# A change to a kernel

A Trainium2 kernel in Tile. Each change is traced through the code before it is run; then its result is given, and at the end why.

## The inputs

From the reference program:

~~~python
D_MODEL = 1024
BATCH = 1
SEQ = 256
DEPTH = 1
HEAD_DIM = 64
N_HEADS = D_MODEL // HEAD_DIM
N_HEADS_SB = N_HEADS // 2
N_HEADS_DIL = N_HEADS - N_HEADS_SB
D_SB = N_HEADS_SB * HEAD_DIM
D_DIL = N_HEADS_DIL * HEAD_DIM
DIL_PATTERNS = ((128, 1), (512, 4), (2048, 16))
BLOCK = 128
N_BUCKETS = 32
MAX_DISTANCE = 2048
N_EXPERTS = 16
N_GROUPS = 4
EXPERTS_PER_GROUP = N_EXPERTS // N_GROUPS
TOP_K = 2
D_FF_EXPERT = 1024
ALPHA = (2.0 * DEPTH) ** 0.25
BETA = (8.0 * DEPTH) ** -0.25
LN_EPS = 1e-5
NEG_INF = -1e30
kernel_name = "hymba_style_sb_dilated_grouped_moe_deepnorm"
_drawn_inputs = setup_inputs
def setup_inputs(seed: int = 0) -> dict:
    key = jax.random.key(seed)
    ks = jax.random.split(key, 20)
    f32 = jnp.float32
    d = D_MODEL
    s_in = d ** -0.5
    nrm = lambda k, shape: jax.random.normal(k, shape, f32)
    x = nrm(ks[0], (BATCH, SEQ, d))
    def qkv_cols(k, width):
        kq, kk, kv = jax.random.split(k, 3)
        return [nrm(kq, (DEPTH, d, width)) * s_in,
                nrm(kk, (DEPTH, d, width)) * s_in,
                nrm(kv, (DEPTH, d, width)) * (s_in * BETA)]
    w_in = jnp.concatenate(qkv_cols(ks[1], D_SB) + qkv_cols(ks[2], D_DIL), axis=-1)
    g_sb = 1.0 + 0.05 * nrm(ks[3], (DEPTH, D_SB))
    g_dil = 1.0 + 0.05 * nrm(ks[4], (DEPTH, D_DIL))
    w_out = nrm(ks[5], (DEPTH, d, d)) * (s_in * BETA)
    ln1_g = 1.0 + 0.05 * nrm(ks[6], (DEPTH, d))
    ln1_b = 0.02 * nrm(ks[7], (DEPTH, d))
    ln2_g = 1.0 + 0.05 * nrm(ks[8], (DEPTH, d))
    ln2_b = 0.02 * nrm(ks[9], (DEPTH, d))
    rel_bias = 0.5 * nrm(ks[10], (N_BUCKETS, N_HEADS_DIL))
    w_router = nrm(ks[11], (d, N_EXPERTS)) * s_in
    b_router = 0.01 * nrm(ks[12], (N_EXPERTS,))
    w_gate = nrm(ks[13], (DEPTH, N_EXPERTS, d, D_FF_EXPERT)) * s_in
    w_up = nrm(ks[14], (DEPTH, N_EXPERTS, d, D_FF_EXPERT)) * (s_in * BETA)
    w_down = nrm(ks[15], (DEPTH, N_EXPERTS, D_FF_EXPERT, d)) * (D_FF_EXPERT ** -0.5 * BETA)
    return {"x": x, "w_in": w_in, "g_sb": g_sb, "g_dil": g_dil, "w_out": w_out,
            "ln1_g": ln1_g, "ln1_b": ln1_b, "ln2_g": ln2_g, "ln2_b": ln2_b,
            "rel_bias": rel_bias, "w_router": w_router, "b_router": b_router,
            "w_gate": w_gate, "w_up": w_up, "w_down": w_down}
def setup_inputs(seed=0):
    import zlib
    import numpy as np
    out = dict(_drawn_inputs(seed))
    spreads = {}
    factors = {'ln2_b': 2.858, 'b_router': 6.426, 'g_sb': 2.72}
    for name, (base, spread) in spreads.items():
        noise = np.random.default_rng([zlib.crc32(name.encode()), seed]).standard_normal(out[name].shape)
        drawn = base * np.exp(spread * noise) if base else spread * noise
        out[name] = __import__('jax').numpy.asarray(drawn.astype(out[name].dtype))
    for name, factor in factors.items():
        out[name] = (out[name] * factor).astype(out[name].dtype)
    return out
~~~

## The kernel

This version passes the check below.

~~~python
import math
from collections import defaultdict
from contextlib import ExitStack
from functools import partial
import numpy as np
import concourse.bass as bass
import concourse.tile as tile
from concourse import bacc, bass_utils, mybir
from concourse.bass import ds
from concourse._compat import with_exitstack
F32 = mybir.dt.float32
I32 = mybir.dt.int32
AF = mybir.ActivationFunctionType
ALU = mybir.AluOpType
AX = mybir.AxisListType
D = 1024
T = 256
NT = T // 128
DH = 64
HG = 8
NP = HG // 2
NB = 32
MAX_DIST = 2048
PATTERNS = ((128, 1), (512, 4), (2048, 16))
E = 16
GRP = 4
EPG = E // GRP
FF = 1024
CAP = 64
ALPHA = 2.0 ** 0.25
LN_EPS = 1e-5
RMS_EPS = 1e-6
NEG = -1e30
C_ID, C_IOTA, C_EPS, C_N = 0, 128, 192, 194
R_EL, R_GW, R_LT, R_N = 0, 64, 80, 208
A_BD, A_MASK, A_REL, A_N = 0, 128, 512, 896
def constants():
    i = np.arange(128)
    c = np.zeros((128, C_N), np.float32)
    c[:, C_ID:C_ID + 128] = np.eye(128)
    c[:, C_IOTA:C_IOTA + CAP] = np.arange(1, CAP + 1)[None, :]
    c[:, C_EPS] = RMS_EPS
    c[:, C_EPS + 1] = LN_EPS
    r = np.zeros((128, R_N), np.float32)
    e = np.arange(EPG)
    r[:, R_EL:R_EL + 64] = np.tile((e[None, :] < e[:, None]).reshape(-1), GRP)[None, :]
    r[:, R_GW:R_GW + E] = np.repeat(np.arange(GRP, 0, -1), EPG)[None, :]
    r[:, R_LT:R_LT + 128] = i[:, None] < i[None, :]
    a = np.zeros((128, A_N), np.float32)
    a[:, A_BD:A_BD + 128] = (i[:, None] // DH == i[None, :] // DH) / DH
    strict = np.where(i[None, :] < i[:, None], 0.0, NEG)
    a[:, A_MASK:A_MASK + 384] = np.concatenate([strict, np.zeros((128, 128)), strict], 1)
    rel = a[:, A_REL:]
    d = 255 - np.arange(384)
    dp = np.maximum(d, 0)
    exact = NB // 2
    large = exact + (np.log(np.maximum(dp, 1).astype(np.float32) / np.float32(exact))
                     / np.float32(math.log(MAX_DIST / exact)) * (NB - exact)).astype(np.int32)
    bucket = np.where(dp < exact, dp, np.minimum(large, NB - 1))
    rel[bucket, np.arange(384)] = 1.0
    n = sum(((d >= 0) & (d <= w) & (d % r_ == 0)).astype(np.int32) for w, r_ in PATTERNS)
    rel[NB] = np.where(n > 0, np.log(np.maximum(n, 1).astype(np.float64)), NEG)
    return c, r, a
EARLY = 18
LATE = 3
ONCE = 2
W_IN, W_OUT = 12, 4
ALONE, PAIRED = 2, 96
FIRST = 8
LATER = 40
CUT = 128
PIECES = ((4, 4, 4, 4, 4), (4, 4, 4, 4, 2))
LAG = 3
BANKS = {"mm": 3, "z": 2, "tr": 1, "om": 2}
SPARE = 6
@with_exitstack
def trunk(ctx: ExitStack, tc: tile.TileContext, x, w_in, g_sb, g_dil, w_out, ln1_g, ln1_b, ln2_g, ln2_b,
          rel_bias, w_router, b_router, w_gate, w_up, w_down, cst_d, rou_d, att_d, out):
    nc = tc.nc
    x, out = x[0], out[0]
    w_in, w_out = w_in[0], w_out[0]
    w_exp = [w_gate[0], w_up[0], w_down[0]]
    def pool(stack, name, bufs=1, **kw):
        return stack.enter_context(tc.tile_pool(name=name, bufs=bufs, reuse_waits="tile", **kw))
    base = pool(ctx, "base")
    dram = pool(ctx, "dram", space=bass.MemoryType.DRAM)
    ps = pool(ctx, "ps", space=bass.MemoryType.PSUM)
    def bank(name):
        return ps.tile([128, 512], F32, name=name, bufs=BANKS[name])
    def follow(i, after, reason):
        tc.add_manual_dep(i.ins, after.ins.name, mybir.DependencyInfo(mybir.DependencyClass.NoSync,
                                                                      mybir.DependencyReason.DATA), reason=reason)
    late = []
    def slot(i):
        p = base if i < EARLY or i == EARLY + LATE else late[0]
        return p.tile([128, 2, D], F32, name=f"s{i}")
    OT, YS = EARLY + LATE, EARLY + LATE + 1
    def load_win(i, col, parts=(4, 4), between={}):
        src = w_in[:, col:col + 512].rearrange("(j p) f -> p j f", j=8)
        halves = [slot(2 * i + h).rearrange("p a b -> p (a b)").rearrange("p (j f) -> p j f", j=4) for h in range(2)]
        j = 0
        for n in parts:
            if j in between:
                between[j]()
            nc.sync.dma_start(halves[j // 4][:, j % 4:j % 4 + n], src[:, j:j + n])
            j += n
        return lambda j: halves[j // 4][:, j % 4]
    def warm(p, a, n, after=None):
        for i in range(n):
            i = nc.tensor.matmul(p[:, 0:128], a, a, start=True, stop=True)
            if after:
                follow(i, after, "in the wait that comes next")
    xs = base.tile([128, NT, D], F32, name="xs")
    cst = base.tile([128, C_N], F32, name="cst")
    def load_x(t, c):
        nc.sync.dma_start(xs[:, t, c * 512:(c + 1) * 512], x[t * 128:(t + 1) * 128, c * 512:(c + 1) * 512])
    load_x(0, 0)
    nc.scalar.dma_start(cst, cst_d)
    nc.scalar.preload_act_table_set("natural_log_exp_and_others")
    c_vs = load_win(0, 1024, (1, 1, 2, 2, 2), {2: lambda: load_x(0, 1)})
    load_x(1, 0)
    load_x(1, 1)
    ident = cst[:, C_ID:C_ID + 128]
    iota = cst[:, C_IOTA:C_IOTA + CAP]
    eps_rms = cst[:, C_EPS:C_EPS + 1]
    eps_ln = cst[:, C_EPS + 1:C_EPS + 2]
    ln_col = base.tile([128, 2, 8], F32, name="ln_col")
    ln1 = base.tile([128, 2, D], F32, name="ln1")
    pos1 = base.tile([128, NT, E], F32, name="pos1")
    gate = base.tile([128, NT, E], F32, name="gate")
    gate_ov = base.tile([128, NT, E], F32, name="gate_ov")
    cnt_i = base.tile([128, E], I32, name="cnt_i")
    most_i = base.tile([128, 1], I32, name="most_i")
    def picked(pair, t):
        pick = late[0].tile([128, 2, CAP], F32, name=f"pick{t}", bufs=1)
        i = nc.vector.tensor_tensor(pick, iota[:, None, :].to_broadcast([128, 2, CAP]),
                                    pos1[:, t, 2 * pair:2 * pair + 2][:, :, None].to_broadcast([128, 2, CAP]),
                                    op=ALU.is_equal)
        if pair:
            follow(i, turned[-1], "the pair before has been gathered")
        return pick.rearrange("p a b -> p (a b)")
    def gather(xp, t):
        pick = picked(0, t)
        for j in range(8):
            nc.tensor.matmul(xp[j // 4][:, j % 4 * 128:(j % 4 + 1) * 128], xs[:, t, j::8], pick,
                             start=t == 0 and j % 4 == 0, stop=t == NT - 1 and j % 4 == 3, skip_group_check=True)
    def turned_back(dst, src, j):
        return nc.vector.tensor_scalar(dst, src, ln_col[:, 0, j:j + 1], ln_col[:, 1, j:j + 1],
                                       op0=ALU.mult, op1=ALU.add)
    turned = []
    def by_model():
        return late[0].tile([128, 8, 128], F32, name="xg", bufs=1)
    def gathered(xp):
        xg = by_model()
        for j in range(8):
            turned.append(turned_back(xg[:, j], xp[j // 4][:, j % 4 * 128:(j % 4 + 1) * 128], j))
        return xg
    seq = [(e, m, j) for e in range(E) for m in range(3) for j in range(8)]
    starts = [*range(0, ALONE, 2), *range(ALONE + 1, PAIRED, 2), *range(PAIRED, len(seq), 2)]
    todo = [seq[n:n + 1 if n == PAIRED - 1 else n + 2] for n in starts]
    todo[-16:] = todo[-12:-4] + [[(e, 2, 2 * q)] for q in range(4) for e in (E - 2, E - 1)]
    order, rest = [], []
    ring = {}
    def source(e, m):
        return w_exp[m][e].rearrange("(p j) f -> p j f", j=8)
    def load_columns(s, e, q):
        s = s.rearrange("p a b -> p (a b)").rearrange("p (j f) -> p j f", j=8)
        src = source(e, 2)[:, :, q * 256:(q + 1) * 256]
        def part(s, src, lo, hi, n):
            for j in range(0, 8, n):
                nc.sync.dma_start(s[:, j:j + n, lo:hi], src[:, j:j + n, lo:hi])
        split = 256 - CUT if q == 3 else 256
        part(s, src, 0, split, PIECES[e - E][q])
        if e == E - 2:
            rest.append((s, src))
        elif split < 256:
            part(*rest[-1], split, 256, PIECES[0][4])
            part(s, src, split, 256, PIECES[1][4])
        return s
    def load(g, i, s=None):
        s = slot(i) if s is None else s
        e, m, j = g[0]
        if e >= E - 2 and m == 2:
            ring[e, j // 2] = load_columns(s, e, j // 2)
            return
        if len(g) == 2 and g[1] == (e, m, j + 1):
            nc.sync.dma_start(s, source(e, m)[:, j:j + 2])
        else:
            for a, (e, m, j) in enumerate(g):
                nc.sync.dma_start(s[:, a], source(e, m)[:, j])
        for a, row in enumerate(g):
            ring[row] = s[:, a], i if a == len(g) - 1 else None
    def load_next(i):
        if todo:
            load(todo.pop(0), i)
        else:
            order.append(i)
    def taken(row, refill=True):
        i = ring.pop(row)[1]
        if refill and i is not None and i < EARLY + LATE:
            load_next(i)
        return i
    def widened(p, row, xg, i):
        w = ring[row][0].rearrange("p (q c r) -> p c q r", c=2, r=4)
        j = row[2]
        for c in range(2):
            nc.tensor.matmul(p[c * CAP:(c + 1) * CAP], xg[:, j, i * CAP:(i + 1) * CAP], w[:, c],
                             start=j == 0, stop=j == 7)
    def ln_rows(dst, g, b):
        for i, v in enumerate((g, b)):
            nc.gpsimd.dma_start(dst[0:1, i], v)
            nc.gpsimd.partition_broadcast(dst[:, i], dst[0:1, i])
    with ExitStack() as mix:
        p_o = pool(mix, "p_o", side="right")
        oT = slot(OT).rearrange("p a b -> p (a b)").rearrange("p (n t) -> p n t", n=2 * NP)
        rou = p_o.tile([128, R_N], F32, name="rou")
        wr = p_o.tile([128, 8, E], F32, name="wr")
        br = p_o.tile([128, E], F32, name="br")
        g_row = p_o.tile([3 * HG, 128], F32, name="g_row")
        gT = p_o.tile([128, 3 * HG], F32, name="gT")
        ones = p_o.tile([128, 128], F32, name="ones")
        nc.vector.memset(ones, 1.0)
        warm(bank("tr"), ones, 6)
        with ExitStack() as att:
            sb = pool(att, "p_x", side="right")
            wk = pool(att, "att", 2)
            xT = sb.tile([128, 8, T], F32, name="xT")
            ac = wk.tile([128, A_N], F32, name="ac", bufs=1)
            nc.sync.dma_start(ac, att_d)
            nc.sync.dma_start(g_row[0:4], g_sb.rearrange("o (t p) -> (o t) p", p=128))
            nc.sync.dma_start(g_row[4:8], g_dil.rearrange("o (t p) -> (o t) p", p=128))
            nc.sync.dma_start(g_row[8:16], ln1_g.rearrange("o (t p) -> (o t) p", p=128))
            nc.sync.dma_start(g_row[16:24], ln1_b.rearrange("o (t p) -> (o t) p", p=128))
            rb = wk.tile([128, HG], F32, name="rb", bufs=1)
            nc.gpsimd.memset(rb, 0.0)
            nc.gpsimd.memset(rb[32:33], 1.0)
            nc.sync.dma_start(rb[0:NB], rel_bias)
            c_qs, c_ks = [load_win(i, c) for i, c in ((1, 0), (2, 512))]
            nc.sync.dma_start(wr, w_router.rearrange("(j p) e -> p j e", p=128))
            nc.sync.dma_start(br, bass.AP(tensor=b_router.tensor, offset=b_router.offset, ap=[[0, 128], [1, E]]))
            nc.sync.dma_start(ln_col[:, 0], ln1_g.rearrange("o (p j) -> (o p) j", j=8))
            nc.sync.dma_start(ln_col[:, 1], ln1_b.rearrange("o (p j) -> (o p) j", j=8))
            nc.sync.dma_start(rou, rou_d)
            ln_rows(ln1, ln1_g, ln1_b)
            nc.vector.tensor_scalar(ln1[:, 1], ln1[:, 1], ALPHA, None, op0=ALU.mult)
            c_vd, c_qd, c_kd = [load_win(i, c) for i, c in ((3, 2560), (4, 1536), (5, 2048))]
            wo = []
            for k in range(W_OUT):
                s = slot(W_IN + k)
                nc.sync.dma_start(s, w_out[k * 256:(k + 1) * 256].rearrange("(k p) d -> p k d", p=128))
                wo.append(s)
            def turn_x(t, j4):
                p = bank("mm")
                for j in range(4):
                    d = (j4 * 4 + j) * 128
                    i = nc.tensor.transpose(p[:, j * 128:(j + 1) * 128], xs[:, t, d:d + 128], ident)
                if t == j4 == 0:
                    warm(bank("tr"), ones, 3, i)
                dst = xT[:, j4 * 4:j4 * 4 + 4, t * 128:(t + 1) * 128]
                nc.any.tensor_copy(dst, p.rearrange("p (j k) -> p j k", j=4))
            turns = {(0, 0): (0, 0), (0, 2): (0, 1), (0, 7): (1, 0), (1, 2): (1, 1)}
            def values(w):
                v = sb.tile([128, NT, 512], F32, name="vv", bufs=2)
                for t in range(NT):
                    p = bank("mm")
                    for j in range(8):
                        if w is c_vs and (t, j) in turns:
                            turn_x(*turns[t, j])
                        nc.tensor.matmul(p, xT[:, j, t * 128:(t + 1) * 128], w(j), start=j == 0, stop=j == 7)
                    nc.any.tensor_copy(v[:, t], p)
                return v
            def keyed(w, i, name, scale, back=False):
                p = bank("mm")
                for j in range(8):
                    nc.tensor.matmul(p[:, 0:T], w(j)[:, i * 128:(i + 1) * 128], xT[:, j], start=j == 0, stop=j == 7)
                r = wk.tile([128, T], F32, name=name)
                if scale:
                    src = p[:, 0:T].rearrange("p (t q) -> p t q", t=NT)
                    nc.scalar.activation(r.rearrange("p (t q) -> p t q", t=NT), src[:, :, ::-1] if back else src,
                                         AF.Copy, scale=DH ** -0.5)
                else:
                    nc.vector.tensor_copy(r, p[:, 0:T])
                return r
            def logits(q, k):
                zs = [bank("z")[:, 0:384] for hh in range(2)]
                for lo, hi, kn in ((0, 128, 128), (128, 384, 256)):
                    for hh in range(2):
                        r = slice(hh * DH, (hh + 1) * DH)
                        t = lo // 128
                        nc.tensor.matmul(zs[hh][:, lo:hi], q[r, t * 128:(t + 1) * 128], k[r, 0:kn],
                                         start=True, stop=True)
                return zs
            def transposed(a, back=False):
                p = bank("tr")[:, 0:384]
                for b in range(3):
                    nc.tensor.transpose(p[:, b * 128:(b + 1) * 128], a[:, b * 128:(b + 1) * 128], ident)
                r = wk.tile([128, 384], F32, name="aT")
                src = p.rearrange("p (b q) -> p b q", b=3)
                i = nc.scalar.copy(r.rearrange("p (b q) -> p b q", b=3), src[:, :, ::-1] if back else src)
                return r, i
            def stick(z):
                zm = wk.tile([128, 384], F32, name="zm")
                nc.vector.tensor_tensor(zm, z, ac[:, A_MASK:A_MASK + 384], op=ALU.add)
                l = wk.tile([128, 384], F32, name="l")
                nc.vector.scalar_tensor_tensor(l, zm, -1.0, zm, op0=ALU.mult, op1=ALU.min)
                nc.scalar.activation(l, l, AF.Exp)
                nc.scalar.activation(l, l, AF.Ln, bias=1.0)
                nc.vector.scalar_tensor_tensor(l, zm, 0.0, l, op0=ALU.max, op1=ALU.add)
                s = wk.tile([128, 384], F32, name="s")
                for lo, hi in ((0, 128), (128, 384)):
                    nc.vector.tensor_tensor_scan(s[:, lo:hi][:, ::-1], l[:, lo:hi][:, ::-1],
                                                 zero.to_broadcast([128, hi - lo]), 0.0, op0=ALU.add, op1=ALU.add)
                nc.vector.tensor_tensor(s, zm, s, op=ALU.subtract)
                nc.scalar.activation(s, s, AF.Exp)
                return transposed(s)
            vec_d = dram.tile([HG, 384], F32, name="vec_d")
            def bias_vector():
                pvec = bank("mm")
                nc.tensor.matmul(pvec[0:HG, 0:384], rb, ac[:, A_REL:A_REL + 384], start=True, stop=True)
                vec = wk.tile([HG, 384], F32, name="vec", bufs=1)
                nc.scalar.copy(vec, pvec[0:HG, 0:384])
                nc.gpsimd.dma_start(vec_d, vec)
                pg = bank("mm")
                nc.tensor.transpose(pg[:, 0:3 * HG], g_row, ident[0:3 * HG, 0:3 * HG])
                nc.vector.tensor_copy(gT, pg[:, 0:3 * HG])
            def bias(h):
                f = wk.tile([128, 256], F32, name="f")
                nc.gpsimd.dma_start(f, bass.AP(tensor=vec_d.tensor, offset=vec_d.offset + h * 384,
                                               ap=[[1, 128], [1, 256]]))
                return f
            def dilated(z, f):
                st = wk.tile([128, 6], F32, name="st")
                l = wk.tile([128, 384], F32, name="l")
                s = wk.tile([128, 384], F32, name="s")
                spans = ((0, 128), (128, 384))
                for t, (lo, hi) in enumerate(spans):
                    nc.vector.tensor_tensor_reduce(l[:, lo:hi], z[:, lo:hi], f[:, 256 - (hi - lo):], 1.0, -3e38,
                                                   ALU.add, ALU.max, st[:, t:t + 1])
                nc.vector.tensor_scalar(st[:, 0:2], st[:, 0:2], -1.0, None, op0=ALU.mult)
                for t, (lo, hi) in enumerate(spans):
                    nc.scalar.activation(s[:, lo:hi], l[:, lo:hi], AF.Exp, bias=st[:, t:t + 1],
                                         accum_out=st[:, 2 + t:3 + t])
                nc.vector.reciprocal(st[:, 4:6], st[:, 2:4])
                for t, (lo, hi) in enumerate(spans):
                    nc.vector.tensor_scalar(s[:, lo:hi], s[:, lo:hi], st[:, 4 + t:5 + t], None, op0=ALU.mult)
                return transposed(s, True)
            zero = wk.tile([128, 1], F32, name="zero", bufs=1)
            nc.gpsimd.memset(zero, 0.0)
            def group(w_q, w_k, w_v, dil):
                v = values(w_v)
                for i in range(NP):
                    if not dil and i == 0:
                        bias_vector()
                    q = keyed(w_q, i, "q", True, dil)
                    k = keyed(w_k, i, "k", False)
                    fs = [bias(2 * i + hh) for hh in range(2)] if dil else None
                    zs = logits(q, k)
                    o = bank("om")
                    heads = [dilated(zs[hh], fs[hh]) if dil else stick(zs[hh]) for hh in range(2)]
                    for n, keys in enumerate((slice(0, 256), slice(256, 384))):
                        for hh, (a, _) in enumerate(heads):
                            c = slice((2 * i + hh) * DH, (2 * i + hh + 1) * DH)
                            mm = nc.tensor.matmul(o[hh * DH:(hh + 1) * DH, n * 128:T], v[:, n, c], a[:, keys],
                                                  start=not n, stop=bool(n))
                            if not hh and not n:
                                follow(mm, heads[1][1], "side by side with the other head's")
                    sq = wk.tile([128, T], F32, name="sq", bufs=1)
                    nc.scalar.activation(sq, o[:, 0:T], AF.Square)
                    m = bank("om")
                    nc.tensor.matmul(m[:, 0:T], ac[:, A_BD:A_BD + 128], sq, start=True, stop=True)
                    rs = wk.tile([128, T], F32, name="rs", bufs=1)
                    nc.scalar.activation(rs, m[:, 0:T], AF.Ln, bias=eps_rms)
                    nc.scalar.activation(rs, rs, AF.Exp, scale=-0.5)
                    n = i + (NP if dil else 0)
                    nc.vector.scalar_tensor_tensor(oT[:, n], o[:, 0:T], gT[:, n:n + 1], rs, op0=ALU.mult, op1=ALU.mult)
            group(c_qs, c_ks, c_vs, False)
            group(c_qd, c_kd, c_vd, True)
        late.append(pool(ctx, "late"))
        first = [todo.pop(FIRST) for _ in range(ONCE)]
        for i in range(W_IN + W_OUT, EARLY):
            load_next(i)
        for i in range(W_IN):
            load_next(i)
        load(first[0], YS)
        for i in range(LATE):
            load_next(EARLY + i)
        wk = pool(mix, "post", 2, side="right")
        load(seq[ALONE:ALONE + 1], None, wk.tile([128, 1, D], F32, name="one", bufs=1))
        wg = wk.tile([128, 8, E], F32, name="wg", bufs=1)
        sums = wk.tile([128, 2, E], F32, name="sums", bufs=1)
        for i, w in enumerate((wg, wr)):
            nc.vector.tensor_tensor(w, wr, gT[:, HG * (i + 1):HG * (i + 2)][:, :, None].to_broadcast([128, 8, E]),
                                    op=ALU.mult)
            nc.vector.tensor_reduce(sums[:, i], w.rearrange("p j e -> p e j"), axis=AX.X, op=ALU.add)
        lp = bank("om")
        nc.tensor.matmul(lp[:, 0:2 * E], ones, sums.rearrange("p a e -> p (a e)"), start=True, stop=True)
        nc.vector.tensor_copy(sums[:, 0], lp[:, 0:E])
        nc.vector.tensor_tensor(sums[:, 1], br, lp[:, E:2 * E], op=ALU.add)
        parts = [[(0, 512), (512, 1024)], [(0, 512), (512, 896), (896, 1024)]]
        pr = [[bank("z" if lo > 512 * (1 - t) else "mm") for lo, hi in parts[t]] for t in range(NT)]
        def project(t, n, ks):
            lo, hi = parts[t][n]
            for k in ks:
                nc.tensor.matmul(pr[t][n][:, 0:hi - lo], oT[:, k, t * 128:(t + 1) * 128],
                                 wo[k // 2][:, k % 2, lo:hi], start=k == 0, stop=k == 7)
        def small(name, *shape):
            return wk.tile([128, *shape], F32, name=name)
        for t in range(NT):
            for n in range(len(parts[t])):
                project(t, n, range(0, 4))
        for i in range(W_OUT // 2):
            load_next(W_IN + i)
        hots = small("hot", NT, E)
        for t in range(NT):
            st = wk.tile([128, 3, 6], F32, name="bst")
            mv = wk.tile([128, 4], F32, name="mv")
            nT = by_model()
            lp = bank("om")
            def land(n):
                s = xs[:, t, slice(*parts[t][n])]
                nc.vector.scalar_tensor_tensor(s, s, ALPHA, pr[t][n][:, 0:parts[t][n][1] - parts[t][n][0]],
                                               op0=ALU.mult, op1=ALU.add)
                nc.vector.bn_stats(st[:, n], s)
            def turn(n, p):
                lo, hi = parts[t][n]
                for j in range(lo, hi, 128):
                    nc.tensor.transpose(p[:, j - lo:j - lo + 128], xs[:, t, j:j + 128], ident)
                nc.scalar.copy(nT[:, lo // 128:hi // 128], p[:, 0:hi - lo].rearrange("p (j c) -> p j c", c=128))
            def route(n):
                for j in range(parts[t][n][0] // 128, parts[t][n][1] // 128):
                    nc.tensor.matmul(lp[:, 0:E], nT[:, j], wg[:, j], start=j == 0, stop=j == 7)
            last = len(parts[t]) - 1
            for n in range(last):
                project(t, n, range(4, 8))
            land(0)
            turn(0, bank("tr"))
            project(t, last, range(4, 8))
            for n in range(1, last + 1):
                land(n)
                turn(n, bank("z" if n < last else "tr"))
            for n in range(last + 1):
                route(n)
            if t == NT - 1:
                load(first[1], OT)
                for i in range(W_OUT // 2, W_OUT):
                    load_next(W_IN + i)
            nc.vector.bn_aggr(mv[:, 0:2], st[:, 0:len(parts[t])].rearrange("p a b -> p (a b)"))
            rs = mv[:, 2:3]
            nc.scalar.activation(rs, mv[:, 1:2], AF.Ln, bias=eps_ln)
            nc.scalar.activation(rs, rs, AF.Exp, scale=-0.5)
            nc.vector.scalar_tensor_tensor(mv[:, 3:4], mv[:, 0:1], -1.0, rs, op0=ALU.mult, op1=ALU.mult)
            z = small("lg", E)
            p = small("p", E)
            st = small("rst", 5)
            nc.vector.scalar_tensor_tensor(z, sums[:, 0], mv[:, 3:4], sums[:, 1], op0=ALU.mult, op1=ALU.add)
            nc.vector.scalar_tensor_tensor(z, lp[:, 0:E], rs, z, op0=ALU.mult, op1=ALU.add)
            nc.vector.tensor_reduce(st[:, 0:1], z, axis=AX.X, op=ALU.max, negate=True)
            last_exp = nc.scalar.activation(p, z, AF.Exp, bias=st[:, 0:1])
            nc.scalar.activation(xs[:, t], xs[:, t], AF.Identity, scale=rs, bias=mv[:, 3:4])
            pe = p.rearrange("p (g e) -> p g e", g=GRP)
            ze = z.rearrange("p (g e) -> p g e", g=GRP)
            other = ze[:, :, None, :].to_broadcast([128, GRP, EPG, EPG])
            own = ze[:, :, :, None].to_broadcast([128, GRP, EPG, EPG])
            cmp = small("cmp", E, 2, EPG)
            ties = cmp[:, :, 1].rearrange("p (g a) b -> p g a b", g=GRP)
            before = rou[:, R_EL:R_EL + 64].rearrange("p (g a b) -> p g a b", g=GRP, a=EPG)
            nc.vector.tensor_tensor(ties, other, own, op=ALU.is_equal)
            nc.vector.tensor_tensor(cmp[:, :, 0].rearrange("p (g a) b -> p g a b", g=GRP), other, own, op=ALU.is_gt)
            nc.vector.tensor_tensor(ties, ties, before, op=ALU.mult)
            rank = small("rank", GRP, EPG)
            nc.vector.tensor_reduce(rank.rearrange("p g e -> p (g e)"), cmp.rearrange("p e a b -> p e (a b)"),
                                    axis=AX.X, op=ALU.add)
            top = small("top", GRP, EPG)
            nc.vector.scalar_tensor_tensor(top, rank, 1.5, pe, op0=ALU.is_lt, op1=ALU.mult)
            two = small("two", E)
            nc.vector.tensor_scalar(two, rank.rearrange("p g e -> p (g e)"), 1.5, None, op0=ALU.is_lt)
            gs = small("gs", 2, GRP)
            nc.vector.tensor_reduce(gs[:, 0], top, axis=AX.X, op=ALU.add)
            nc.vector.tensor_reduce(st[:, 1:2], gs[:, 0], axis=AX.X, op=ALU.max)
            nc.vector.scalar_tensor_tensor(gs[:, 1], gs[:, 0], st[:, 1:2], rou[:, R_GW:R_GW + E:EPG],
                                           op0=ALU.is_ge, op1=ALU.mult)
            nc.vector.tensor_reduce(st[:, 2:3], gs[:, 1], axis=AX.X, op=ALU.max)
            hot = hots[:, t]
            nc.vector.scalar_tensor_tensor(hot, rou[:, R_GW:R_GW + E], st[:, 2:3], two,
                                           op0=ALU.is_equal, op1=ALU.mult)
            pp = bank("om")
            for b in range(t):
                nc.tensor.matmul(pp[:, 0:E], ones, hots[:, b], start=b == 0, stop=False)
            placed = nc.tensor.matmul(pp[:, 0:E], rou[:, R_LT:R_LT + 128], hot, start=t == 0, stop=True)
            nc.vector.scalar_tensor_tensor(pos1[:, t], pp[:, 0:E], 1.0, hot, op0=ALU.add, op1=ALU.mult)
            if t == 0:
                xp = [bank("mm") for j4 in range(2)]
            if t:
                gather(xp, t)
            with tc.high_priority(offset=-LATER):
                if not t:
                    gather(xp, t)
                nc.vector.scalar_tensor_tensor(gate[:, t], p, 1.0, hot, op0=ALU.mult, op1=ALU.mult,
                                               accum_out=st[:, 3:4])
                nc.vector.reciprocal(st[:, 4:5], st[:, 3:4])
                nc.vector.tensor_scalar(gate[:, t], gate[:, t], st[:, 4:5], None, op0=ALU.mult)
                nc.vector.scalar_tensor_tensor(gate_ov[:, t], pos1[:, t], CAP + 0.5, gate[:, t],
                                               op0=ALU.is_gt, op1=ALU.mult)
        xg = gathered(xp)
        with tc.high_priority(offset=-LATER):
            pp = bank("om")
            for t in range(NT):
                i = nc.tensor.matmul(pp[:, 0:E], ones, hots[:, t], start=t == 0, stop=t == NT - 1)
                follow(i, placed, "the places first")
            nc.vector.tensor_copy(cnt_i, pp[:, 0:E])
            mostf = small("mostf", 1)
            nc.vector.tensor_reduce(mostf, pp[:, 0:E], axis=AX.X, op=ALU.max)
            nc.vector.tensor_copy(most_i, mostf)
            warm(bank("z"), ident, 3, placed)
        gate0 = bank("mm")
        for row in seq[:ALONE + 1]:
            widened(gate0, row, xg, 0)
            taken(row)
    wk = pool(ctx, "exp", side="right")
    def table(name, after):
        follow(nc.scalar.preload_act_table_set(name), after, "one function set after another")
    table("silu_and_others", last_exp)
    most = nc.values_load(most_i[0:1, 0:1], min_val=0, max_val=T)
    held, fin = [], []
    acc = ys2 = last_silu = None
    toks = [slice(t * 128, (t + 1) * 128) for t in range(NT)]
    def quarters(v, c):
        return v.rearrange("p (h c f) -> p c h f", h=2, c=2)[:, c]
    def both(p):
        return p.rearrange("p (h f) -> p h f", h=2)
    class Gather:
        def __init__(self, pair):
            self.pair = pair
            self.pick = [None] * NT
            self.xp = [None, None]
            self.xt = [None, None]
            self.xg = None
        def rows(self, c, t):
            if self.pick[t] is None:
                self.pick[t] = picked(self.pair, t)
            if not t:
                self.xp[c] = bank("z")
            nc.tensor.matmul(self.xp[c], self.pick[t], xs[:, t, c * 512:(c + 1) * 512], start=t == 0, stop=t == NT - 1)
            if t == NT - 1:
                nc.scalar.copy(ys2[:, 1, c * 512:(c + 1) * 512], self.xp[c])
        def turn(self, h):
            if not h:
                self.xg = by_model()
            p = bank("z")
            for j in range(4 * h, 4 * h + 4):
                nc.tensor.transpose(p[:, j % 4 * 128:(j % 4 + 1) * 128], ys2[:, 1, j::8], ident)
            for j in range(4 * h, 4 * h + 4):
                turned.append(turned_back(self.xg[:, j], p[:, j % 4 * 128:(j % 4 + 1) * 128], j))
    backs = {}
    def put_back(pair):
        p = bank("z")
        for t in range(NT):
            wp = wk.tile([128, 2, CAP], F32, name=f"wp{t}", bufs=1)
            for i in range(2):
                e = 2 * pair + i
                nc.vector.tensor_scalar(wp[:, i], iota, pos1[:, t, e:e + 1], gate[:, t, e:e + 1],
                                        op0=ALU.is_equal, op1=ALU.mult)
            nc.tensor.transpose(p[:, t * 128:(t + 1) * 128], wp.rearrange("p a b -> p (a b)"), ident)
        backs[pair] = wk.tile([128, T], F32, name="back", bufs=1)
        nc.any.tensor_copy(backs[pair], p[:, 0:T])
    def spread(pair, t, c):
        p = bank("om")
        nc.tensor.matmul(p, backs[pair][:, toks[t]], ys2[:, 0, c * 512:(c + 1) * 512], start=True, stop=True)
        a = acc[:, t, c * 512:(c + 1) * 512]
        nc.vector.tensor_tensor(a, a, p, op=ALU.add)
    def residual():
        nonlocal acc
        acc = slot(OT)
        for t in range(NT):
            nc.vector.scalar_tensor_tensor(acc[:, t], xs[:, t], ALPHA, ln1[:, 0], op0=ALU.mult, op1=ALU.mult)
            nc.gpsimd.tensor_tensor(acc[:, t], acc[:, t], ln1[:, 1], op=ALU.add)
    def settle(t, c):
        if not c:
            fin.append([bank(("om", "z")[t]) for _ in range(2)])
        nc.tensor.matmul(both(fin[t][c]), ident, quarters(acc[:, t], c), start=True, stop=False,
                         skip_group_check=True)
    def expert(e, xg, others):
        nonlocal last_silu, ys2
        i = e % 2
        def other(*place):
            for f in others.pop(place, ()):
                f()
        gu = []
        for m in range(2):
            p = gate0 if e == m == 0 else bank("mm")
            for j in range(ALONE + 1 if e == m == 0 else 0, 8):
                other("gu"[m], j)
                widened(p, (e, m, j), xg, i)
                hold = e == SPARE and m == 0 and j < 6
                s = taken((e, m, j), not hold)
                if hold and s is not None:
                    held.append(s)
            gu.append(p)
        h = wk.tile([128, 512], F32, name="h", bufs=1)
        last_silu = nc.scalar.activation(h, gu[0], AF.Silu)
        other("t", 0)
        p = bank("mm")
        hT = wk.tile([128, 4, 2, CAP], F32, name="hT", bufs=2)
        for rs in (range(0, 2), range(2, 4)):
            a, b = (v.rearrange("p (q r) -> p q r", r=4)[:, :, rs[0]:rs[0] + 2] for v in (h, gu[1]))
            nc.vector.tensor_tensor(a, a, b, op=ALU.mult)
            for r in rs:
                nc.tensor.transpose(p[:, r * 128:(r + 1) * 128], h[:, r::4], ident)
            nc.scalar.copy(hT[:, rs[0]:rs[0] + 2].rearrange("p r c s -> p (r c s)"),
                           p[:, rs[0] * 128:rs[0] * 128 + 256])
        if e < E - 2:
            y = bank("tr")
            for j in range(8):
                other("d", j)
                w = ring[e, 2, j][0]
                for c in range(2):
                    nc.tensor.matmul(y[c * CAP:(c + 1) * CAP], hT[:, j % 4, j // 4], w[:, c * 512:(c + 1) * 512],
                                     start=j == 0, stop=j == 7)
                taken((e, 2, j))
            if e == 0:
                ys2 = slot(YS)
                residual()
            for c in range(2):
                nc.any.tensor_copy(ys2[i * CAP:(i + 1) * CAP, 0, c * 512:(c + 1) * 512], y[c * CAP:(c + 1) * CAP])
        assert not others, others
        return hT
    def pairs(first, end):
        nonlocal xg
        for pair in range(first, end):
            a, b = defaultdict(list), defaultdict(list)
            if pair > first:
                for n, (t, c) in enumerate((t, c) for t in range(NT) for c in range(2)):
                    a["g", 2 + n].append(partial(spread, pair - 1, t, c))
            a["u", 2].append(partial(put_back, pair))
            if pair < E // 2 - 1:
                nxt = Gather(pair + 1)
                if pair:
                    a["t", 0].append(partial(nxt.rows, 0, 0))
                else:
                    b["g", 4].append(partial(nxt.rows, 0, 0))
                b["u", 0].append(partial(nxt.rows, 0, 1))
                b["u", 4].append(partial(nxt.rows, 1, 0))
                b["t", 0].append(partial(nxt.rows, 1, 1))
                b["d", 3].append(partial(nxt.turn, 0))
                b["d", 4].append(partial(nxt.turn, 1))
            else:
                a["t", 0].append(partial(settle, 0, 0))
                b["g", 4].append(partial(settle, 0, 1))
                b["u", 0].append(partial(settle, 1, 0))
                b["t", 0].append(partial(settle, 1, 1))
            hTs = [expert(2 * pair + i, xg, o) for i, o in enumerate((a, b))]
            if pair < E // 2 - 1:
                xg = nxt.xg
        if end < E // 2:
            for t in range(NT):
                for c in range(2):
                    spread(end - 1, t, c)
        return hTs
    with tc.manual_schedule(engines={mybir.EngineType.PE}):
        pairs(0, SPARE // 2 + 1)
    overflow(tc, most, held, slot, bank, xs, ident, turned_back, cnt_i, gate_ov, w_exp, acc)
    for i in held:
        load_next(i)
    with tc.manual_schedule(engines={mybir.EngineType.PE}):
        hTs = pairs(SPARE // 2 + 1, E // 2)
    back = backs[E // 2 - 1]
    ln2, last = slot(order.pop(0)), slot(order.pop(0))
    ln_rows(ln2, ln2_g, ln2_b)
    table("natural_log_exp_and_others", last_silu)
    edges = [0, 256, 512, 768, D - CUT, D]
    chunks = list(zip(edges, edges[1:]))
    st = [wk.tile([128, len(chunks), 6], F32, name="bst", bufs=2) for t in range(NT)]
    def land(n, after):
        lo, hi = chunks[n]
        for t in range(NT):
            p = fin[t][lo // 256 % 2][:, lo // 512 * 256 + lo % 256:][:, 0:hi - lo]
            i = nc.tensor.matmul(p, back[:, toks[t]], last[:, 0, lo:hi], start=False, stop=True,
                                 skip_group_check=True)
            follow(i, after, "the rows are on their way meanwhile")
            nc.vector.bn_stats(st[t][:, n], p)
        return i
    for n, (lo, hi) in enumerate(chunks):
        y = bank("mm")[:, 0:hi - lo]
        for step in range(8 + LAG):
            for c, j in ((0, step), (1, step - LAG)):
                if not 0 <= j < 8:
                    continue
                w = ring[E - 2 + c, lo // 256][:, j, lo % 256:][:, 0:hi - lo]
                i = nc.tensor.matmul(y[c * CAP:(c + 1) * CAP], hTs[c][:, j % 4, j // 4], w, start=j == 0, stop=j == 7)
                if n and step == LAG and c == 0:
                    follow(i, landed, "the rows before land first")
            if n and step == LAG - 1:
                landed = land(n - 1, i)
        nc.scalar.copy(last[:, 0, lo:hi], y)
    land(len(chunks) - 1, i)
    mvs = [wk.tile([128, 4], F32, name="mv", bufs=2) for t in range(NT)]
    for mv, s in zip(mvs, st):
        stats = nc.vector.bn_aggr(mv[:, 0:2], s.rearrange("p a b -> p (a b)"))
        nc.scalar.activation(mv[:, 2:3], mv[:, 1:2], AF.Ln, bias=eps_ln)
        nc.scalar.activation(mv[:, 2:3], mv[:, 2:3], AF.Exp, scale=-0.5)
        nc.vector.scalar_tensor_tensor(mv[:, 3:4], mv[:, 0:1], -1.0, mv[:, 2:3], op0=ALU.mult, op1=ALU.mult)
    for t, c in ((0, 0), (1, 1), (0, 1), (1, 0)):
        s, g, b, o = (quarters(v, c) for v in (acc[:, t], ln2[:, 0], ln2[:, 1], out[toks[t]]))
        f = both(fin[t][c])
        mv = mvs[t]
        if t == c == 1:
            nc.scalar.activation(s, f, AF.Identity, scale=mv[:, 2:3], bias=mv[:, 3:4])
        for h in ((slice(0, 1), slice(1, 2)) if t else (slice(0, 2),)):
            if t == c == 1:
                nc.gpsimd.tensor_tensor(s[:, h], s[:, h], g[:, h], op=ALU.mult)
                nc.gpsimd.tensor_tensor(s[:, h], s[:, h], b[:, h], op=ALU.add)
            else:
                i = nc.vector.scalar_tensor_tensor(s[:, h], f[:, h], mv[:, 0:1], g[:, h],
                                                   op0=ALU.subtract, op1=ALU.mult)
                if t == c == 0:
                    follow(i, stats, "all deviations first")
                nc.vector.scalar_tensor_tensor(s[:, h], s[:, h], mv[:, 2:3], b[:, h], op0=ALU.mult, op1=ALU.add)
            (nc.scalar if t == c == 1 else nc.sync).dma_start(o[:, h], s[:, h])
def overflow(tc, most, slots, slot, bank, xs, ident, turned_back, cnt_i, gate_ov, w_exp, acc):
    nc = tc.nc
    with tc.If(most > CAP):
        xo = slot(slots[0]).rearrange("p a b -> p (a b)").rearrange("p (j t) -> p j t", j=8)
        wgu = slot(slots[1]).rearrange("p a b -> p (a b)").rearrange("p (m j f) -> p m j f", m=2, j=8)
        wd = slot(slots[2])
        for t in range(NT):
            for j in range(8):
                p = bank("z")
                nc.tensor.transpose(p[:, 0:128], xs[:, t, j::8], ident)
                turned_back(xo[:, j, t * 128:(t + 1) * 128], p[:, 0:128], j)
        with tc.For_i(0, E) as e:
            n = nc.values_load(cnt_i[0:1, ds(e, 1)], min_val=0, max_val=T)
            with tc.If(n > CAP):
                py = [[bank("om") for c in range(2)], [bank("tr"), bank("z")]]
                for f in range(8):
                    for m in range(2):
                        src = w_exp[m][ds(e, 1)].rearrange("o (p j) f -> p (o j) f", j=8)
                        nc.gpsimd.dma_start(wgu[:, m], src[:, :, f * 128:(f + 1) * 128])
                    src = w_exp[2][ds(e, 1)].rearrange("o (k p) f -> p (o k) f", p=128)
                    nc.gpsimd.dma_start(wd[:, 0], src[:, f])
                    pgu = []
                    for m in range(2):
                        p = bank("mm")[:, 0:T]
                        for j in range(8):
                            nc.tensor.matmul(p, wgu[:, m, j], xo[:, j], start=j == 0, stop=j == 7)
                        pgu.append(p)
                    hT = wd[:, 1, 0:T]
                    nc.scalar.activation(hT, pgu[0], AF.Silu)
                    nc.vector.tensor_tensor(hT, hT, pgu[1], op=ALU.mult)
                    for t in range(NT):
                        for c in range(2):
                            nc.tensor.matmul(py[t][c], hT[:, t * 128:(t + 1) * 128], wd[:, 0, c * 512:(c + 1) * 512],
                                             start=f == 0, stop=f == 7)
                for t in range(NT):
                    for c in range(2):
                        a = acc[:, t, c * 512:(c + 1) * 512]
                        nc.vector.scalar_tensor_tensor(a, py[t][c], gate_ov[:, t, ds(e, 1)], a,
                                                       op0=ALU.mult, op1=ALU.add)
_INS = ["x", "w_in", "g_sb", "g_dil", "w_out", "ln1_g", "ln1_b", "ln2_g", "ln2_b", "rel_bias", "w_router",
        "b_router", "w_gate", "w_up", "w_down"]
def kernel(**inputs):
    nc = bacc.Bacc("TRN2", target_bir_lowering=False, num_devices=1, dynamic_dma_scratch_size=4096)
    arrays, args = {}, []
    data = [(n, np.ascontiguousarray(inputs[n])) for n in _INS] + list(zip(("cst", "rou", "att"), constants()))
    for name, a in data:
        arrays[f"in_{name}_dram"] = a
        args.append(nc.dram_tensor(f"in_{name}_dram", a.shape, mybir.dt.from_np(a.dtype), kind="ExternalInput").ap())
    args.append(nc.dram_tensor("out_0_dram", (1, T, D), F32, kind="ExternalOutput").ap())
    with tile.TileContext(nc) as tc:
        trunk(tc, *args)
    r = bass_utils.run_bass_kernel_spmd(nc, [arrays], core_ids=[0])
    return r.results[0]["out_0_dram"]
~~~

## The check

Each version is built for the chip and then run in the instruction-level simulator with its race detector on. The run must end, and the outputs must be finite and agree with the reference within bounds. A version can fail by a data race, a semaphore race, a deadlock, NaN or inf, wrong values, a read of memory that it has not written, or a refusal by the build. The simulator fills memory that was never written with NaN and refuses most reads of bytes that still belong to an earlier tile. Tile gives a tile its slot at its first write; tiles of one tag take their slots in the order in which the code first writes them, while other ready work may be reordered; a deadlock over slots is found when the kernel is built.

## Change 1, to the kernel above

~~~diff
--- before.py
+++ after.py
@@ -599,15 +599,15 @@
         h = wk.tile([128, 512], F32, name="h", bufs=1)
         last_silu = nc.scalar.activation(h, gu[0], AF.Silu)
         other("t", 0)
-        p = bank("mm")
         hT = wk.tile([128, 4, 2, CAP], F32, name="hT", bufs=2)
-        for rs in (range(0, 2), range(2, 4)):
+        for rs, p in ((range(0, 2), bank("mm")), (range(2, 4), bank("om" if e < E - 2 else "tr"))):
             a, b = (v.rearrange("p (q r) -> p q r", r=4)[:, :, rs[0]:rs[0] + 2] for v in (h, gu[1]))
             nc.vector.tensor_tensor(a, a, b, op=ALU.mult)
             for r in rs:
                 nc.tensor.transpose(p[:, r * 128:(r + 1) * 128], h[:, r::4], ident)
             nc.scalar.copy(hT[:, rs[0]:rs[0] + 2].rearrange("p r c s -> p (r c s)"),
                            p[:, rs[0] * 128:rs[0] * 128 + 256])
+        other("t", 1)
         if e < E - 2:
             y = bank("tr")
             for j in range(8):
@@ -624,45 +624,34 @@
                 nc.any.tensor_copy(ys2[i * CAP:(i + 1) * CAP, 0, c * 512:(c + 1) * 512], y[c * CAP:(c + 1) * CAP])
         assert not others, others
         return hT
-    def pairs(first, end):
+    def general():
+        overflow(tc, most, held, slot, bank, xs, ident, turned_back, cnt_i, gate_ov, w_exp, acc)
+        for i in held:
+            load_next(i)
+    def pairs():
         nonlocal xg
-        for pair in range(first, end):
+        for pair in range(E // 2):
             a, b = defaultdict(list), defaultdict(list)
-            if pair > first:
-                for n, (t, c) in enumerate((t, c) for t in range(NT) for c in range(2)):
-                    a["g", 2 + n].append(partial(spread, pair - 1, t, c))
-            a["u", 2].append(partial(put_back, pair))
+            if pair:
+                a["g", 2] = [partial(spread, pair - 1, t, c) for t in range(NT) for c in range(2)]
             if pair < E // 2 - 1:
                 nxt = Gather(pair + 1)
-                if pair:
-                    a["t", 0].append(partial(nxt.rows, 0, 0))
-                else:
-                    b["g", 4].append(partial(nxt.rows, 0, 0))
-                b["u", 0].append(partial(nxt.rows, 0, 1))
-                b["u", 4].append(partial(nxt.rows, 1, 0))
-                b["t", 0].append(partial(nxt.rows, 1, 1))
-                b["d", 3].append(partial(nxt.turn, 0))
-                b["d", 4].append(partial(nxt.turn, 1))
+                rows = [partial(nxt.rows, c, t) for c in range(2) for t in range(NT)]
+                b["d", 4] = [partial(nxt.turn, h) for h in range(2)]
             else:
-                a["t", 0].append(partial(settle, 0, 0))
-                b["g", 4].append(partial(settle, 0, 1))
-                b["u", 0].append(partial(settle, 1, 0))
-                b["t", 0].append(partial(settle, 1, 1))
+                rows = [partial(settle, t, c) for t in range(NT) for c in range(2)]
+            places = [a["t", 0], a["t", 1], b["t", 0], b["t", 1]]
+            places[0].append(partial(put_back, pair))
+            for place, f in zip(places if pair else [places[2]] * 2 + [places[3]] * 2, rows):
+                place.append(f)
+            if pair == SPARE // 2:
+                b["g", 6].append(general)
             hTs = [expert(2 * pair + i, xg, o) for i, o in enumerate((a, b))]
             if pair < E // 2 - 1:
                 xg = nxt.xg
-        if end < E // 2:
-            for t in range(NT):
-                for c in range(2):
-                    spread(end - 1, t, c)
         return hTs
     with tc.manual_schedule(engines={mybir.EngineType.PE}):
-        pairs(0, SPARE // 2 + 1)
-    overflow(tc, most, held, slot, bank, xs, ident, turned_back, cnt_i, gate_ov, w_exp, acc)
-    for i in held:
-        load_next(i)
-    with tc.manual_schedule(engines={mybir.EngineType.PE}):
-        hTs = pairs(SPARE // 2 + 1, E // 2)
+        hTs = pairs()
     back = backs[E // 2 - 1]
     ln2, last = slot(order.pop(0)), slot(order.pop(0))
     ln_rows(ln2, ln2_g, ln2_b)
@@ -718,7 +707,7 @@
             (nc.scalar if t == c == 1 else nc.sync).dma_start(o[:, h], s[:, h])
 def overflow(tc, most, slots, slot, bank, xs, ident, turned_back, cnt_i, gate_ov, w_exp, acc):
     nc = tc.nc
-    with tc.If(most > CAP):
+    with tc.If(most > CAP, preferred_fallthrough_block=False):
         xo = slot(slots[0]).rearrange("p a b -> p (a b)").rearrange("p (j t) -> p j t", j=8)
         wgu = slot(slots[1]).rearrange("p a b -> p (a b)").rearrange("p (m j f) -> p m j f", m=2, j=8)
         wd = slot(slots[2])
~~~

### Trace

1. The hunks, in order.
- Hunk 1, `expert`: the transposes of `h` go to two PSUM tiles, `bank("mm")` for r = 0, 1 and `bank("om")` (or `bank("tr")` for e = 14, 15) for r = 2, 3. A new hook `other("t", 1)` follows.
- Hunk 2, `pairs`: one loop over 8 pairs. All four `spread` calls move to ("g", 2). `put_back`, `rows` and `settle` move to the "t" hooks, and both `turn` calls to ("d", 4). `general`, which is `overflow` plus the refill of `held`, is called at ("g", 6) of expert 7, inside `manual_schedule`. Tags touched include "mm" (3), "z" (2), "tr" (1), "om" (2), "back", "xg", `ys2`, and the slots `s{i}`.
- Hunk 3, `overflow`: `tc.If` gains `preferred_fallthrough_block=False`. The signature of `tc.If` is not among the printed lines.

2. The second transpose tile. For r = 2, 3 the writes are `p[:, r * 128:(r + 1) * 128]`, columns 256 to 512. The copy reads `p[:, rs[0] * 128:rs[0] * 128 + 256]`, also 256 to 512. Every byte read is written under the new tile. The destination is fp32 PSUM, written by TensorE and read by ScalarE, both legal.

3. "om" and "tr" for e < 14. The four spread tiles of pair 0 are written at expert 2, ("g", 2). Each is freed by its `nc.vector.tensor_tensor(a, a, p, op=ALU.add)`, which needs only `acc` and the matmul. Two slots rotate, and the second transpose tile then takes one that is free. `y = bank("tr")` is freed by the copies into `ys2`.

4. Last pair: do the `fin` tiles starve a tag? For pair 7, `rows` is settle(0,0), (0,1), (1,0), (1,1), placed at a t0, a t1, b t0, b t1.
- `fin[0]` takes both "om" slots during expert 14, after the spreads of pair 6 at ("g", 2).
- Experts 14 and 15 use "tr" for the second tile, and `if e < E - 2` skips `y`, so the single "tr" slot alternates cleanly.
- `put_back(7)` writes its "z" tile at a t0. The tile is freed by `nc.any.tensor_copy(backs[pair], p[:, 0:T])` before `fin[1]` needs both "z" slots at b t0 and b t1.
- `settle` reads `acc` after all spreads of pair 6, which precede it in trace order.

5. "back" has `bufs=1`. `spread(pair - 1)` reads the old tile at ("g", 2), and `put_back(pair)` writes the new one at ("t", 0), later in the same expert. The readers come first on TensorE, so no cycle forms there.

6. `Gather`, middle pair, e.g. pair 2.
- rows(0,0) at a t0 opens `xp[0]` on "z", beside the `put_back` tile: two slots.
- rows(0,1) at a t1 closes it and copies to `ys2[:, 1, 0:512]`.
- rows(1,0) and rows(1,1) at b t0 and b t1 do the same for `xp[1]`.
- At b d4 both turns read `ys2[:, 1, j::8]`, which is fully written by then. `by_model()` replaces "xg" after expert b's last `widened`.
- Pair 0 puts all rows in b, where `ys2 = slot(YS)` already exists from `if e == 0`.
- `picked` follows `turned[-1]`, the turns of the pair before, which are earlier in the trace.
- Every hook key is popped: "g" j = 2 and 6 lie in range(0, 8), and ("d", 4) exists only for pairs below 7. `assert not others` holds.

7. Contents of `held` when `general` runs. Expert 6 holds rows m = 0, j < 6. With `starts` = 0, 3, 5, …, the groups there are (odd, even) pairs. Row (6,0,0) is index 144, the end of group (143,144), and rows 146 and 148 also end groups. That gives three slots, matching `slots[0..2]`, all appended before expert 7 begins. Does the later refill starve the ring? The three refills now come at expert 7's gate, earlier than in the old code, where they followed expert 7 entirely, so nothing is delayed.

8. Data that `overflow` reads. `xs`, `cnt_i` and `gate_ov` are written in the routing phase. `acc` is written by `residual()` at e = 0. `overflow` only adds into `acc`, so moving it ahead of pair 3's spreads changes the order of summation alone.

9. PSUM tiles alive across the `If`. The call happens in the gate loop of expert 7: `p = ... bank("mm")`, then `other("gu"[m], j)` before `widened(p, (e, m, j), xg, i)`. At j = 6 the tile has taken matmuls j = 0 to 5 and still needs j = 6 and 7, the `Silu`, and nothing else after `h` is formed. It is written before the block and finished only after it, so it holds one "mm" slot throughout. An `If` block is scheduled as one unit, and no outside instruction interleaves with it. Two of the three "mm" slots remain.

10. Demand on "mm" inside the block. For each f, `for m in range(2): p = bank("mm")[:, 0:T]` makes two tiles. `pgu[0]` is freed by the `Silu`, and `pgu[1]` by `tensor_tensor(hT, hT, pgu[1])`. At f = 0 two slots are used. At f = 1 the first tile waits for the `Silu` of f = 0, which needs only earlier matmuls. At f = 7 the pattern is the same. Two slots are enough, so no cycle arises on "mm".

11. Demand on the other tags. `py` needs two "om", one "tr" and one "z".
- "om": the last users are pair 2's spreads and expert 6's second transpose tile, all closed.
- "tr": expert 6's `y` is freed by its `ys2` copies.
- "z": `xp[0]` of Gather(4) is closed at a t1 and the `put_back` tile at a t0, while rows(1,0) comes only at b t0. Both slots are free.
- The hook at ("g", 6) therefore sits where only the gate tile is open.

12. Written-bits of the open gate group. The Trainium skill's page "PSUM — Partial Sum Buffer" states that a starting matmul clears the bits of its own bank only. The gate tile's bank is not reused inside the block, since a live tile keeps its slot. Matmuls j = 6 and 7 with `start=False` add onto the partial sum whether the branch runs or not.

13. Neighbours on TensorE. The block now lies inside `tc.manual_schedule(engines={PE})`, between matmuls j = 5 and j = 6. Everything the block needs from outside is traced before it. The refilled `slot(i)` tiles follow the block's readers under the same tag. How `manual_schedule` treats an inner `If` and `For_i` is not printed. On ScalarE the block uses `Silu`, the same function as the experts around it.

14. Weighing. No printed line yields a certain fault. The riskiest new access is the accumulation into expert 7's gate tile across the `If`. It is closed by `BANKS` giving "mm" 3 slots against two `pgu` tiles inside the block. What remains open is the builder's handling of the new keyword and of control flow under `manual_schedule`, which would show as a refusal or a deadlock at build. On the printed lines, this version is expected to pass.

Verdict before the run: it passes the check (chance of passing: 66 in 100).

### Result

The version deadlocked.

~~~text
DeadlockException: Deadlock detected!
Tile wp0_2709 (needed by I-2710, InstTensorScalarPtr from kernel.py::561) is waiting for a slot of tag 'wp0' (without tag= or offset=, a tile's tag is its name) of pool 'exp' (bufs=1); all of that tag's slots are held by wp0_2475.
Tile wp1_2713 (needed by I-2714, InstTensorScalarPtr from kernel.py::561) is waiting for a slot of tag 'wp1' (without tag= or offset=, a tile's tag is its name) of pool 'exp' (bufs=1); all of that tag's slots are held by wp1_2479.
Tile mm_2093 (needed by I-2007, BassTileConditionalBlock from kernel.py::710) is waiting for a slot of tag 'mm' (without tag= or offset=, a tile's tag is its name) of pool 'ps' (bufs=3); only 1 of that tag's slots is held (by mm_1988), but this control-flow block can't start until as many are free as its body uses.
Tile s17_2320 (needed by I-2321, InstDMACopy from kernel.py::187) is waiting for a slot of tag 's17' (without tag= or offset=, a tile's tag is its name) of pool 'base' (bufs=1); all of that tag's slots are held by s17_1802.
Tile s0_2327 (needed by I-2328, InstDMACopy from kernel.py::187) is waiting for a slot of tag 's0' (without tag= or offset=, a tile's tag is its name) of pool 'base' (bufs=1); all of that tag's slots are held by s0_1808.
Tile s1_2333 (needed by I-2334, InstDMACopy from kernel.py::187) is waiting for a slot of tag 's1' (without tag= or offset=, a tile's tag is its name) of pool 'base' (bufs=1); all of that tag's slots are held by s1_1832.
Tile s2_2339 (needed by I-2340, InstDMACopy from kernel.py::187) is waiting for a slot of tag 's2' (without tag= or offset=, a tile's tag is its name) of pool 'base' (bufs=1); all of that tag's slots are held by s2_1838.
Tile s3_2345 (needed by I-2346, InstDMACopy from kernel.py::187) is waiting for a slot of tag 's3' (without tag= or offset=, a tile's tag is its name) of pool 'base' (bufs=1); all of that tag's slots are held by s3_1863.
[cut]
~~~

## Trying a fix

The message's third entry decides: the block at `tc.If` (I-2007) waits to begin its `mm_2093`. `mm` has three slots, one held by `mm_1988`, and a block starts only when as many are free as its body uses. Two are free, so that use is counted as three, though steps 9 and 10 took two to be enough. `b["g", 6].append(general)` sets it off: expert 7's gate tile, likely `mm_1988`, has taken j = 0 to 5. TensorE's manual order puts j = 6 and 7 behind the block, so neither can move. The `wp0`, `wp1` and `s…` waits likely follow from this; the list is cut. A repair can call the block with no `mm` tile open. At ("g", 0) the hook precedes the gate tile's first write, and `general` still stays inside the single loop.

~~~diff
--- before.py
+++ after.py
@@ -646,5 +646,5 @@
                 place.append(f)
             if pair == SPARE // 2:
-                b["g", 6].append(general)
+                b["g", 0].append(general)
             hTs = [expert(2 * pair + i, xg, o) for i, o in enumerate((a, b))]
             if pair < E // 2 - 1:
~~~

Before j = 0 the new gate tile holds no slot, and expert 6's `mm` tiles, its `y`, its `om` tile and both closed `z` tiles have all their readers traced earlier, so every bank can become free. `held` already has its three entries, and their refills only move earlier. The live `pick`, `back`, `xg` and `ys2` tiles share no tag with the body. The remaining risk is a hidden fault in the later pairs or in control flow under the manual schedule. Chance of passing: 83 in 100.

The patched version passed the check.

The pass confirms that the block can start when no "mm" tile has been written and left open; the patched version was not run on a chip. The patch cures the fault for the check. It gives up the block's place after six steps of expert 7's gate group, but keeps the single loop and the one manual schedule. `preferred_fallthrough_block=False` was not tested alone. Two free slots were refused, the tag has three in all, and the patched version could be built, so the block's body counts as using all three.

## Why change 1 failed

The deciding rule comes from the message: a control-flow block "can't start until as many are free as its body uses". The body makes 8 × 2 = 16 "mm" tiles, and two free slots were refused. The gate tile is released only by `nc.scalar.activation(h, gu[0], AF.Silu)`. In the original kernel `overflow` followed the whole of expert 7, with no "mm" tile open. The cycle lies in the build's slot allocation.

On a chip. The build stops while the instructions are being ordered, so no program exists and nothing reaches a chip.

The trace in hindsight. Step 10 went wrong: "Two slots are enough, so no cycle arises on "mm"." It counted the tiles alive at one time inside the body and assumed, unchecked, that the block could start with two free slots. Step 9 already held the facts: the gate tile is open across the block, and the block is scheduled as one unit. The printed `for f in range(8)` and `for m in range(2)` let the body rotate through every slot of `"mm": 3`. Step 13's "Everything the block needs from outside is traced before it" missed the gate tile's release. Step 14 repeated the error of step 10 when it set the 3 "mm" slots against "two `pgu` tiles inside the block" and called the risk closed.

Step 7 miscounted, without effect on the result. Index 144 lies beyond `PAIRED` = 96, where groups are (even, odd): (144, 145), (146, 147), (148, 149). They end at j = 1, 3 and 5, which still gives three held slots, and the patched version passed with them.

To carry over. When a control-flow block such as a `tc.If` is moved into the middle of other work, list for each tag the tiles already written whose release needs instructions ordered after the block. Compare the slots left with all the slots the body can rotate through, not with its peak of live tiles.
